# A change to a kernel

A Trainium2 kernel in raw Bass. Each change is traced through the code before it is run; then its result is given, and at the end why.

## The inputs

From the reference program:

~~~python
D_MODEL = 1024
BATCH = 1
SEQ = 256
DEPTH = 2
N_MIXERS = 2
N_SB_LAYERS = (DEPTH + 1) // 2
N_MLA_LAYERS = DEPTH // 2
Q_BLOCK = 128
EPS = 1e-6
SB_HEADS = 16
SB_HEAD_DIM = D_MODEL // SB_HEADS
MLA_HEADS = 16
MLA_Q_LORA = 256
MLA_KV_LORA = 128
MLA_NOPE_DIM = 64
MLA_ROPE_DIM = 32
MLA_V_DIM = 64
ROPE_THETA = 10000.0
D_FF = 2816
FFN_RESIDUAL_WEIGHT = 0.5
N_NORMS_PER_LAYER = 6
N_A_LAYERS = DEPTH // 2
N_B_LAYERS = DEPTH - N_A_LAYERS
M_HEADS = 4
M_DV = D_MODEL // M_HEADS
M_DK = M_DV // 2
M_CHUNK = 64
GATE_CAP = 15.0
M_QK_W = M_HEADS * M_DK
M_V_W = M_HEADS * M_DV
M_IN_COLS = 2 * M_QK_W + 2 * M_V_W + 2 * M_HEADS
M_SPLITS = [M_QK_W, 2 * M_QK_W, 2 * M_QK_W + M_V_W, 2 * M_QK_W + 2 * M_V_W, 2 * M_QK_W + 2 * M_V_W + M_HEADS]
A_HEAD_DIM = 64
A_Q_HEADS = D_MODEL // A_HEAD_DIM
A_KV_HEADS = 4
A_GROUP = A_Q_HEADS // A_KV_HEADS
WINDOW = 128
ROPE_DIM = A_HEAD_DIM // 4
ROPE_THETA_2 = 500000.0
D_FF_2 = 4 * D_MODEL
PLE_DIM = 256
LN_EPS = 1e-5
def setup_inputs(seed=0):
    out = dict(first_inputs(seed))
    for name, value in second_inputs(seed + 1).items():
        if name != "x":
            out[name + "_2"] = value
    return out
def setup_inputs(seed=0):
    import zlib
    import numpy as np
    out = dict(_drawn_inputs(seed))
    spreads = {}
    factors = {'a_b_igate_2': 64.0,
     'a_head_norm_g_2': 36.907,
     'kv_b_2': 8.0,
     'b_b_q_2': 50.167,
     'b_sinks_2': 8.0,
     'b_b_o_2': 4.262,
     'ple_b_gate_2': 8.0}
    for name, (base, spread) in spreads.items():
        noise = np.random.default_rng([zlib.crc32(name.encode()), seed]).standard_normal(out[name].shape)
        drawn = base * np.exp(spread * noise) if base else spread * noise
        out[name] = __import__('jax').numpy.asarray(drawn.astype(out[name].dtype))
    for name, factor in factors.items():
        out[name] = (out[name] * factor).astype(out[name].dtype)
    return out
~~~

## The kernel

This version passes the check below. Parts that the changes do not touch are left out, as marked.

~~~python
from contextlib import ExitStack
import numpy as np
import concourse.bass as bass
from concourse import mybir
F32 = mybir.dt.float32
F32R = mybir.dt.float32r
I32 = mybir.dt.int32
ALU = mybir.AluOpType
ACT = mybir.ActivationFunctionType
AX = mybir.AxisListType
P = 128
S = 256
T = S // P
D = 1024
KD = D // P
BANK = 512
RAW = 2
RING = 4
# ... lines 19 to 23 left out
MG = FF2 // GW
EPS = 1e-6
LN_EPS = 1e-5
HEADS = 16
HD = 64
PAIRS = HEADS // 2
QB = 3 * P
# ... lines 31 to 37 left out
M_DK = 128
# ... lines 39 to 41 left out
ALPHA = 4 ** 0.25
# ... lines 43 to 48 left out
STAGES = ["ffn", "sb", "ffn", "ffn", "mla", "ffn", "mlstm", "mlp", "ple", "swa", "mlp", "ple"]
class Chain:
    def __init__(self, eng, sem):
        self.eng, self.sem, self.n = eng, sem, 0
    def link(self, ins):
        self.n += 1
        ins.then_inc(self.sem, 1)
        self.eng.wait_ge(self.sem, self.n)
    def count(self, ins):
        self.n += 1
        ins.then_inc(self.sem, 1)
def inverse_frequencies(theta, width):
    return (np.float32(theta) ** (-(np.arange(0, width, 2, dtype=np.float32) / np.float32(width)))).astype(np.float32)
def build(nc, a, out):
    ctx = ExitStack()
    with ctx:
        def sb(name, shape, dt=F32):
            return ctx.enter_context(nc.sbuf_tensor(name, shape, dt))
        def sem(name):
            return ctx.enter_context(nc.semaphore(name))
        x = sb("x_rows", [P, T, D])
        xn = sb("scratch_rows", [P, T, D])
# ... lines 71 to 75 left out
        hTh = sb("hidden_high", [P, 3, 2, S], F32R)
        hTl = sb("hidden_low", [P, 3, 2, S], F32R)
        hid = sb("hidden", [P, 3, BANK])
        vec = sb("row_vectors", [P, 3, D])
# ... lines 80 to 84 left out
        stat = sb("stat", [P, 64])
        with nc.sbuf_tensor("work_front", [P, 9216], F32), nc.sbuf_tensor("softplus_halves", [P, 2, 4, QB], F32R) as halves, \
                nc.sbuf_tensor("exact_masks", [P, 4, P], F32R) as sb_masks:
# ... lines 88 to 107 left out
        acc = ctx.enter_context(nc.psum_tensor("acc", [P, T, D], F32))
# ... lines 109 to 115 left out
        unit_done = sem("unit_done")
        x_loaded = [sem(f"x_loaded_{t}") for t in range(T)]
        result = sem("result_ready")
        x_ready = sem("x_ready")
# ... lines 120 to 123 left out
        ident_ready = sem("ident_ready")
        std_ready = sem("root_mean_square_ready")
        eps_ready = sem("eps_ready")
        var_ready = sem("variance_ready")
# ... lines 128 to 133 stand in the diff
        turned = sem("turned")
        turned_high = sem("turned_high_ready")
        turned_kept = sem("turned_kept")
        act_ready = sem("activation_ready")
# ... lines 138 to 143 left out
        dve_chain = sem("dve_chain")
# ... lines 145 to 181 left out
        plan, at = [], 0
# ... lines 183 to 201 left out
        def ring(tensor, u):
            if tensor is raw:
# ... lines 204 to 208 left out
        for name, U, _ in plan:
# ... lines 210 to 216 left out
            k, n = NARROW[u]
            return slot(tensor, u, k)[:, :, 0:n]
        def turned_hidden(groups, j):
# ... lines 220 to 225 stand in the diff
            return U + (r if r < 2 else 2 * r - 2)
        def mlp_down_unit(U, r):
            return U + min(2 * r + 3, r + MG)
# ... lines 229 to 242 left out
        hid_flat = hid.rearrange("p b n -> p (b n)")
# ... lines 244 to 293 left out
        def rope(E, order, rows, sin, cos, n, at, tiles=range(T)):
# ... lines 295 to 300 left out
            for t in tiles:
                c = cos[:, t, :].unsqueeze(1).broadcast_to([P, heads, n])
                s_ = sin[:, t, :].unsqueeze(1).broadcast_to([P, heads, n])
                for dst, src, by in ((0, x1, c), (1, x2, s_), (2, x2, c), (3, x1, s_)):
                    last = E.tensor_tensor(prods[dst][:, t], src[:, t], by, ALU.mult)
# ... lines 306 to 308 left out
            for t in tiles:
                last = E.tensor_tensor(x1[:, t], prods[0][:, t], prods[1][:, t], ALU.subtract)
                order.count(last)
                last = E.tensor_tensor(x2[:, t], prods[2][:, t], prods[3][:, t], ALU.add)
# ... lines 313 to 321 left out
        def _(sp):
# ... lines 323 to 332 left out
            def ffn(U, l, f):
# ... lines 334 to 341 left out
            def mlp(U, l):
# ... lines 343 to 362 left out
            first = slot(raw, 0, 8)
# ... lines 364 to 408 left out
            last = T * (len(STAGES) - 1)
# ... lines 410 to 417 left out
        def _(pool):
# ... lines 419 to 439 left out
            for bias in (causal, window):
                nc.gpsimd.memset(bias[:, :], 0.0).then_inc(pool_chain, 1)
# ... lines 442 to 458 left out
            def mlstm_stage(s, nv):
                if s:
                    pool.wait_ge(x_ready, T * s)
# ... lines 462 to 469 left out
                pool.wait_ge(vec_loaded[nv % 3], 16 * (nv // 3 + 1))
                for t in range(T):
                    pool.wait_ge(ml["o_kept"], t + 1)
                    nc.gpsimd.tensor_tensor(ml_gate[:, t, :], ml_gate[:, t, :], vec[:, nv % 3, :],
                                            ALU.mult).then_inc(ml["gated"], 1)
# ... lines 475 to 482 left out
            def vectors(upto):
                while sent[0] < min(upto, len(VECTORS)):
                    n = sent[0]
                    if n >= 3:
# ... lines 487 to 489 left out
                        else:
                            pool.wait_ge(x_ready, T * (s + 1))
                    v = VECTORS[n][0]
                    pool.dma_start(vec[:, n % 3, 0:v.shape[0]], v.partition_broadcast(P)).then_inc(vec_loaded[n % 3], 16)
# ... lines 494 to 507 left out
        def _(pe):
            def wait_unit(u):
                pe.wait_ge(unit_ready, u + 1)
            def product(dst, left, right, first, last):
                (lh, ll), (rh, rl) = left, right
                nc.tensor.matmul(dst, lh, rh, start=first, stop=False)
                nc.tensor.matmul(dst, lh, rl, start=False, stop=False)
                return nc.tensor.matmul(dst, ll, rh, start=False, stop=last)
            fresh, mix_fresh = [None] * T, [None]
            def turn_half(name, c):
                for t in range(T):
                    pe.wait_ge(mixed, MIXED_AT[name] + T * c + t + 1)
                    for k in range(4 * c, 4 * c + 4):
                        at = (k % 2) * S + t * P
                        mm = nc.tensor.transpose(mix_bank(name, k // 2)[:, at:at + P], xn[:, t, k * P:(k + 1) * P],
# ... lines 523 to 531 stand in the diff
                        mm = nc.tensor.matmul(dst, rows, scales[:, :], start=True, stop=True)
                    else:
                        mm = nc.tensor.transpose(dst, rows, ident[:, :])
                    if k % 2:
                        mm.then_inc(turned, 1)
                fresh[t] = m
            def wait_turned(k, t):
                if fresh[t] is not None and k % 2 == 0:
                    pe.wait_ge(turned_kept, KD * fresh[t] + 4 * t + k // 2 + 1)
                if mix_fresh[0] is not None and k % 2 == 0:
                    pe.wait_ge(mix_kept, KD // 2 * mix_fresh[0] + k // 2 + 1)
                if k >= KD - 2:
                    fresh[t] = mix_fresh[0] = None
            def half_up(u, h, bank):
                wh, wl = slot(whi, u, 8), slot(wlo, u, 8)
                c = slice(h * P, (h + 1) * P)
                for k in range(KD):
                    mm = product(wk[:, bank, h * S:(h + 1) * S], (wh[:, k, c], wl[:, k, c]),
# ... lines 550 to 555 left out
            def joined_half(u, h, bank):
                wh, wl = slot(whi, u, 8), slot(wlo, u, 8)
# ... lines 558 to 570 left out
            def group_rows(u, t, col):
                wh, wl = slot(whi, u, 8), slot(wlo, u, 8)
# ... lines 573 to 593 left out
            def turn_hidden(dst, rows):
                for k in range(2):
                    for t in range(T):
                        mm = nc.tensor.transpose(dst[:, k * S + t * P:k * S + (t + 1) * P], rows(k, t), ident[:, :])
                mm.then_inc(hidden_turned, 1)
# ... lines 599 to 609 stand in the diff
                for t in range(T):
                    mm = down_tile(u, b, t, first, False)
                mm.then_inc(unit_done, 1)
            def last_down(u, hidden, buffers, r, between):
                for t in range(T):
# ... lines 615 to 623 left out
                    if t == 0:
                        mm.then_inc(result, 1)
            def row_tile(u, dst, k0, t, n):
                wh, wl = slot(whi, u, 4), slot(wlo, u, 4)
# ... lines 628 to 633 left out
            def row_product(U, dst, halves=2, n=BANK, last=False, turn_second=None):
                for c in range(halves):
# ... lines 636 to 638 left out
                    elif last and c == halves - 1:
                        for t in range(T):
# ... lines 641 to 646 left out
                            if t == 0:
                                mm.then_inc(result, 1)
# ... lines 649 to 654 left out
            def out_product(U, name, o):
# ... lines 656 to 666 left out
                for t in range(T):
                    for c in range(2):
                        if t == 0:
                            wait_unit(U + 2 + c)
# ... lines 671 to 676 stand in the diff
                def down(r):
                    pe.wait_ge(hidden_ready, H + r + 1)
                    group_down(ffn_units(U, r + 1)[2], r % 2, r == 0)
# ... lines 680 to 682 left out
                turn_hidden(turned_hidden(1, 0), lambda k, t: hid[:, 0, t * GW + k * P:t * GW + (k + 1) * P])
# ... lines 684 to 696 left out
            def mlp(U, H, turn_second, n):
# ... lines 698 to 723 left out
            def sb_stage(U, turn_second):
                row_product(U, lambda t, c: acc[:, t, c * BANK:(c + 1) * BANK], turn_second=turn_second)
                def group(n, half):
# ... lines 727 to 730 left out
                    wh, wl = slot(whi, U + 4 + n, 8), slot(wlo, U + 4 + n, 8)
# ... lines 732 to 737 left out
                def out_tile(u, c, k0, t):
                    wait_unit(u)
                    wh, wl = slot(whi, u, 4), slot(wlo, u, 4)
# ... lines 741 to 780 left out
                halves = iter([(n, half) for n in range(8) for half in range(2)])
# ... lines 782 to 789 left out
                for p in range(PAIRS):
# ... lines 791 to 798 left out
                    groups(behind.get(p, 0))
# ... lines 800 to 810 left out
                mm.then_inc(unit_done, 1)
                for t in range(T):
                    for c in range(2):
# ... lines 814 to 819 stand in the diff
                late = name == "swa"
                def turn_probs(h):
                    pe.wait_ge(sm["probs_ready"], h + 1)
# ... lines 823 to 867 left out
            def mla_stage(U, turn_second):
# ... lines 869 to 874 left out
                def q_tile(u, t, dsts):
                    wait_unit(u)
                    wh, wl = slot(whi, u, 2), slot(wlo, u, 2)
# ... lines 878 to 906 left out
                wh, wl = whi[:, u % RING, :], wlo[:, u % RING, :]
# ... lines 908 to 915 left out
                def v_tile(t):
                    wh, wl = slot(whi, u, HEADS), slot(wlo, u, HEADS)
# ... lines 918 to 948 left out
            def mlstm_stage(U, turn_second, o):
# ... lines 950 to 952 left out
                wh, wl = slot(whi, u, 8), slot(wlo, u, 8)
# ... lines 954 to 1014 left out
            def swa_stage(U, turn_second):
# ... lines 1016 to 1050 left out
                def turn_late():
                    pe.wait_ge(swa_s["roped"], 2)
                    for b in range(2):
                        for e in range(2):
                            for t in range(T):
                                at = BANK + e * S + t * P
# ... lines 1057 to 1059 left out
            def ple_stage(U, n, turn_second):
# ... lines 1061 to 1063 left out
                wh, wl = slot(whi, u, 2), slot(wlo, u, 2)
                for t in range(T):
# ... lines 1066 to 1068 left out
                    for c in range(2):
                        for k in range(2):
                            q = slice(c * BANK, (c + 1) * BANK)
                            dst = acc[:, 0, q] if t else wk[:, c, :]
                            mm = product(dst, (hTh[:, 1, k, r], hTl[:, 1, k, r]),
                                         (wh[:, k, q], wl[:, k, q]), k == 0, k == 1)
# ... lines 1075 to 1079 left out
                nc.tensor.matmul(acc[:, 0, 0:P], ident[:, :], ident[:, :], start=True, stop=True)
            pe.wait_ge(gains_loaded, 48)
            nc.tensor.transpose(acc[:, 1, BANK:BANK + NG], gain_rows[:, :], ident[0:NG, 0:NG]).then_inc(gains_turned, 1)
            m = rows = hidden = outs = 0
# ... lines 1084 to 1090 stand in the diff
                        nc.tensor.transpose(acc[:, 1, BANK:BANK + 4], pos_rows[:, :], ident[0:4, 0:4]).then_inc(pos_turned, 1)
# ... lines 1092 to 1098 stand in the diff
                    turn_rows(0)
                m, rows = m + 1, rows + scaled
                if name == "ffn":
                    ffn(U, hidden, turn_second, between)
# ... lines 1103 to 1107 left out
                if name == "mlp":
                    mlp(U, hidden, turn_second, n)
# ... lines 1110 to 1114 left out
                if name == "ple":
                    ple_stage(U, n, turn_second)
                if name in ("mla", "mlstm", "swa"):
                    out_product(U + STAGE_UNITS[name] - 4, name, outs)
                    outs += 1
        @block.scalar
# ... lines 1121 to 1127 stand in the diff
                    act.wait_ge(unit_done, u - RING + 1)
                A(part(whi, u), part(raw, u), ACT.Copy).then_inc(high_ready, 1)
            def split_to(u):
                while next_unit[0] < min(u, TOTAL):
                    split(next_unit[0])
                    next_unit[0] += 1
            def root_mean_square(src, t, at, half=False):
                sums[0] += 1
                A(xn[:, t, :], src, ACT.Square, accum_out=stat[:, at:at + 1]).then_inc(squared, 1)
# ... lines 1137 to 1142 stand in the diff
                    act.wait_ge(turned, KD * m + 4 * t + b + 1)
                    if gain is None:
                        A(xTh[:, 2 * b:2 * b + 2, r], wk[:, b, t * S:(t + 1) * S].rearrange("p (k s) -> p k s", k=2),
                          ACT.Copy).then_inc(turned_high, 1)
                    else:
                        for k in (2 * b, 2 * b + 1):
                            ins = A(xTh[:, k, r], wk[:, b, t * S + (k % 2) * P:t * S + (k % 2 + 1) * P], ACT.Copy,
                                    scale=gain[:, k:k + 1])
                        ins.then_inc(turned_high, 1)
            def keep_mixed(name, o, pairs):
                for b in pairs:
                    act.wait_ge(mix_turned, KD // 2 * o + b + 1)
                    A(xTh[:, 2 * b:2 * b + 2, :].rearrange("p k s -> p (k s)"), mix_bank(name, b),
                      ACT.Copy).then_inc(mix_high, 1)
            def enter_first(m, gain):
                act.wait_ge(x_loaded[0], 16)
                root_mean_square(x[:, 0, :], 0, 4)
# ... lines 1160 to 1165 left out
                next_unit[0] = 1
                keep_turned(m, gain, 0, range(2, KD // 2))
                split_to(2)
                act.wait_ge(x_loaded[1], 16)
                root_mean_square(x[:, 1, :], 1, 5)
                keep_turned(m, gain, 1)
# ... lines 1172 to 1192 stand in the diff
                for t in range(T):
                    act.wait_ge(var_ready, T * norms + t + 1)
                    A(stat[:, 2 + t:3 + t], stat[:, 11 + 2 * t:12 + 2 * t], ACT.Sqrt,
                      bias=eps[:, 2:3]).then_inc(dev_ready, 1)
# ... lines 1197 to 1200 left out
            def leave_ple(n, U, m):
                act.preload_act_table_set("sigmoid_and_others")
                for t in range(T):
                    act.wait_ge(ple_s["biased"], T * n + t + 1)
                    A(xn[:, t, :], xn[:, t, :], ACT.Sigmoid).then_inc(ple_s["gate"], 1)
# ... lines 1206 to 1211 left out
            def hidden_step(h, back, bank, source, buffer, func, unit, splits, sums):
# ... lines 1213 to 1217 left out
                if sums:
                    act.wait_ge(summed, sums)
                    A(hid[:, buffer, :], source, func).then_inc(act_ready, 1)
                else:
                    A(hid[:, buffer, :], wk[:, bank, :], func).then_inc(act_ready, 1)
# ... lines 1223 to 1226 left out
                A(hTh[:, buffer].rearrange("p k s -> p (k s)"), hid[:, buffer, :], ACT.Copy).then_inc(hidden_high, 1)
                split(splits[-1])
            def open_hidden(U, H, F, func, r):
# ... lines 1230 to 1233 left out
                if r == 1:
                    A(hid[:, 0, :].rearrange("p (t n) -> p t n", t=T), acc[:, :, 0:GW], func).then_inc(act_ready, 1)
                else:
                    for t in range(T):
                        A(hid[:, t, :], acc[:, t, 0:BANK], func).then_inc(act_ready, 1)
                if r == 1:
                    split(U + 4)
                for j in range(r):
                    act.wait_ge(hidden_turned, F + j + 1)
                    A(hTh[:, j].rearrange("p k s -> p (k s)"), turned_hidden(r, j), ACT.Copy).then_inc(hidden_high, 1)
# ... lines 1244 to 1246 left out
            def ffn(U, H, F):
# ... lines 1248 to 1254 left out
            def mlp(U, H, F, n):
                open_hidden(U, H, F, ACT.Relu, 2)
                for r in range(2, MG):
                    up = mlp_up_unit(U, r)
                    last = r == MG - 1
# ... lines 1260 to 1264 left out
                A(hTh[:, 1].rearrange("p k s -> p (k s)"), wk[:, 0, :], ACT.Copy).then_inc(ple_s["high"], 1)
            def sb_stage(U):
# ... lines 1267 to 1270 left out
                def logs(h):
# ... lines 1272 to 1274 left out
                    A(e, e, ACT.Ln, bias=1.0).then_inc(sbs["log_ready"], 1)
# ... lines 1276 to 1307 left out
            def attention(name, o, sm, sink):
# ... lines 1309 to 1314 left out
                for h in range(HEADS):
                    act.wait_ge(sm["max_ready"], h + 1)
                    for t, c in ((0, slice(0, P)), (1, slice(P, QB))):
                        e, at = raised(name, h)[:, c], 2 * head(name, h) + t
# ... lines 1319 to 1332 left out
            def mla_stage(U, o):
                def squares(t):
                    act.wait_ge(*((unit_done, U + 2) if t else (mla_s["in_ready"], 1)))
                    for j, (at, width) in enumerate(((0, Q_LORA), (Q_LORA, KV_LORA))):
                        chain.count(A(xn[:, t, at:at + width], acc[:, t, at:at + width], ACT.Square,
                                      accum_out=stat[:, 16 + 2 * t + j:17 + 2 * t + j]))
                    act.wait_ge(act_chain, chain.n)
                    for j, width in enumerate((Q_LORA, KV_LORA)):
                        A(stat[:, 20 + 2 * t + j:21 + 2 * t + j], stat[:, 16 + 2 * t + j:17 + 2 * t + j], ACT.Sqrt,
                          scale=1.0 / width, bias=eps[:, 0:1]).then_inc(mla_s["squares"], 1)
# ... lines 1343 to 1363 left out
            def mlstm_stage(U, o):
                def keep_q(j):
                    act.wait_ge(unit_done, U + 6 + j)
                    A(ml_q[:, 2 * j:2 * j + 2, :].rearrange("p h s -> p (h s)"), wk[:, 1 + j, :], ACT.Copy,
                      scale=M_DK ** -0.5).then_inc(ml["q_kept"], 1)
                def deviation(p):
                    act.wait_ge(ml["var_ready"], p + 1)
                    A(ml_half[:, 4 * p:4 * p + 4], ml_var[:, 4 * p:4 * p + 4], ACT.Sqrt,
                      bias=eps[:, 2:3]).then_inc(ml["dev_ready"], 1)
# ... lines 1373 to 1377 left out
                A(ML_PRE, ML_PRE, ACT.Tanh, scale=1.0 / GATE_CAP).then_inc(ml["tanh"], 1)
# ... lines 1379 to 1381 left out
                A(ML_LOG, ML_LOG, ACT.Ln, bias=1.0).then_inc(ml["log"], 1)
# ... lines 1383 to 1387 left out
                A(ML_FLOOR, ML_FLOOR, ACT.Exp, scale=-1.0).then_inc(ml["floor_ready"], 1)
# ... lines 1389 to 1406 left out
            act.dma_start(gain_rows[0:12 * KD, :], g.rearrange("l n (k p) -> (l n k) p", p=P)).then_inc(gains_loaded, 16)
            act.dma_start(gain_rows[12 * KD:12 * KD + 2, :],
                          a["mla_q_norm"].rearrange("l (k p) -> (l k) p", p=P)).then_inc(gains_loaded, 16)
            act.dma_start(gain_rows[12 * KD + 2:NG, :], a["mla_kv_norm"]).then_inc(gains_loaded, 16)
# ... lines 1411 to 1413 left out
            for s, (name, U, n) in enumerate(plan + [(None, TOTAL, 0)]):
                scaled = name in ("ffn", "sb", "mla")
# ... lines 1416 to 1454 left out
        def _(dve):
            chain = Chain(dve, dve_chain)
            V = nc.vector
            next_unit = [0]
# ... lines 1459 to 1461 left out
            def split_to(u):
                while next_unit[0] < min(u, TOTAL):
                    split(next_unit[0])
                    next_unit[0] += 1
            def keep_turned(m, gain, t, pairs=range(KD // 2)):
                r = slice(t * P, (t + 1) * P)
                for b in pairs:
                    dve.wait_ge(turned_high, KD * m + 4 * t + b + 1)
                    if gain is None:
                        V.tensor_tensor(xTl[:, 2 * b:2 * b + 2, r], wk[:, b, t * S:(t + 1) * S].rearrange("p (k s) -> p k s", k=2),
                                        xTh[:, 2 * b:2 * b + 2, r].bitcast(F32), ALU.subtract).then_inc(turned_kept, 1)
                    else:
                        for k in (2 * b, 2 * b + 1):
                            ins = V.scalar_tensor_tensor(xTl[:, k, r], wk[:, b, t * S + (k % 2) * P:t * S + (k % 2 + 1) * P],
                                                         gain[:, k:k + 1], xTh[:, k, r].bitcast(F32),
                                                         ALU.mult, ALU.subtract)
                        ins.then_inc(turned_kept, 1)
            def keep_mixed(name, o, pairs):
                for b in pairs:
                    dve.wait_ge(mix_high, KD // 2 * o + b + 1)
# ... lines 1482 to 1488 stand in the diff
            def scale_rows(t):
                wait_std()
                y = stat[:, 32 + t:33 + t]
                chain.link(V.reciprocal(y, stat[:, 6 + t:7 + t]))
                if t == 0:
                    ins = V.tensor_scalar(scales[:, :], ident[:, :], y, None, ALU.mult)
                else:
                    ins = V.tensor_scalar(xn[:, t, :], x[:, t, :], y, None, ALU.mult)
                ins.then_inc(scales_ready, 1)
            def wait_result(s, U, t):
                if t == 0:
                    dve.wait_ge(result, s)
                else:
                    dve.wait_ge(unit_done, U)
            def enter_first(m, gain):
                def first_half(c, after, done):
                    k = slice(4 * c, 4 * c + 4)
                    dve.wait_ge(after, 1)
                    V.tensor_tensor(slot(wlo, 0, 8)[:, k, :], slot(raw, 0, 8)[:, k, :], slot(whi, 0, 8)[:, k, :].bitcast(F32),
                                    ALU.subtract).then_inc(done, 1)
# ... lines 1509 to 1511 left out
                first_half(0, first_high, first_low)
# ... lines 1513 to 1515 left out
                first_half(1, high_ready, unit_ready)
                next_unit[0] = 1
                keep_turned(m, gain, 0, range(2, KD // 2))
                split_to(2)
                scale_rows(1)
# ... lines 1521 to 1535 stand in the diff
                weighted(0)
                inverse(0)
                add(0)
                if scaled:
# ... lines 1540 to 1544 left out
                if scaled:
                    keep_turned(m, gain, 0)
                add(1)
                if scaled:
# ... lines 1549 to 1553 left out
            def keep_hidden(h, buffer, z):
                dve.wait_ge(act_ready, h + 1)
                V.tensor_tensor(hid[:, buffer, :], hid[:, buffer, :], z, ALU.mult).then_inc(hidden_made, 1)
# ... lines 1557 to 1561 left out
            def open_hidden(U, H, r):
                split(U + 3)
                dve.wait_ge(unit_done, U + 2)
                if r == 1:
                    dve.wait_ge(act_ready, H + 1)
                    e = hid[:, 0, :].rearrange("p (t n) -> p t n", t=T)
                    V.tensor_tensor(e, e, acc[:, :, GW:2 * GW], ALU.mult).then_inc(hidden_made, 1)
                else:
                    for t in range(T):
                        dve.wait_ge(act_ready, H + t + 1)
                        V.tensor_tensor(hid[:, t, :], hid[:, t, :], acc[:, t, 0:BANK], ALU.mult).then_inc(hidden_made, 1)
# ... lines 1573 to 1582 left out
            def ffn(U, H):
                open_hidden(U, H, 1)
                for r in range(1, FG):
                    gate, up, _ = ffn_units(U, r)
                    dve.wait_ge(unit_done, gate + 1)
                    add_halves(hid[:, r % 2, :], 0).then_inc(summed, 1)
# ... lines 1589 to 1603 left out
            def mlp(U, H, n):
# ... lines 1605 to 1619 left out
                V.tensor_tensor(hTl[:, 1].rearrange("p k s -> p (k s)"), wk[:, 0, :],
                                hTh[:, 1].rearrange("p k s -> p (k s)").bitcast(F32), ALU.subtract).then_inc(ple_s["kept"], 1)
            def sb_stage(U):
                def keep_q(j):
                    dve.wait_ge(unit_done, U + 5 + 2 * j)
                    V.tensor_scalar(sb_q[:, 2 * j:2 * j + 2, :].rearrange("p j s -> p (j s)"), sb_rows(2 * j),
                                    HD ** -0.5, None, ALU.mult).then_inc(sbs["q_kept"], 1)
# ... lines 1627 to 1677 left out
            def attention(name, o, U, sm, scale, bias, sink, after_two):
                slots = 4 if sink else 3
                def raise_scores(h):
# ... lines 1681 to 1683 left out
                    ins = V.scalar_tensor_tensor(raised(name, h), wk[:, h % 2, 0:QB], scale, bias[:, :], ALU.mult, ALU.add)
# ... lines 1685 to 1714 left out
                def outputs(c):
# ... lines 1716 to 1722 left out
                    for t in range(T):
                        ins = V.tensor_tensor(xn[:, t, c * BANK:(c + 1) * BANK].rearrange("p (h w) -> p h w", w=HD),
# ... lines 1725 to 1743 left out
            def mla_stage(U, outs):
                k_rows = xn[:, :, 3 * P + NOPE:3 * P + MLA_W]
                def rows(t):
# ... lines 1747 to 1789 left out
            def mlstm_stage(U, outs):
# ... lines 1791 to 1812 left out
                for h in range(M_HEADS):
# ... lines 1814 to 1817 left out
                    V.scalar_tensor_tensor(e[:, S:QB], minus_m[:, P:S], ml_cols[:, 0, 1, h:h + 1], ml_bound[:, S:QB],
                                           ALU.add, ALU.min).then_inc(ml["bounded"], 1)
# ... lines 1820 to 1829 left out
                def normalize(p):
# ... lines 1831 to 1837 left out
                    dve.wait_ge(dve_chain, chain.n)
# ... lines 1839 to 1845 left out
                    V.tensor_tensor(var, var, den, ALU.mult).then_inc(ml["var_ready"], 1)
# ... lines 1847 to 1855 left out
                    for t in range(T):
                        for h in (2 * p, 2 * p + 1):
                            c, j = slice(h * M_DV, (h + 1) * M_DV), T * h + t
                            ins = V.tensor_scalar(xn[:, t, c], xn[:, t, c], ml_scale[:, j:j + 1], None, ALU.mult)
                            ins.then_inc(mixed, 1) if h % 2 else chain.count(ins)
# ... lines 1861 to 1864 left out
                for h in range(M_HEADS):
                    dve.wait_ge(ml["decay_ready"], h + 1)
                    dve.wait_ge(ml["scores_ready"], h + 1)
                    V.tensor_tensor(ml_scores[:, h, :], wk[:, h, 0:QB], ml_decay[:, h, :],
                                    ALU.mult).then_inc(ml["weights_ready"], 1)
# ... lines 1870 to 1880 left out
            def swa_stage(U, outs, nv):
                split_to(U + 4)
                dve.wait_ge(unit_done, U + 2)
                dve.wait_ge(vec_loaded[nv % 3], 16 * (nv // 3 + 1))
                for t in range(T):
                    ins = V.tensor_tensor(swa_kv[:, t, :], acc[:, t, BANK:D], vec[:, nv % 3, 0:BANK], ALU.add)
# ... lines 1887 to 1889 left out
                dve.wait_ge(vec_loaded[nv % 3], 16 * (nv // 3 + 1))
                def keep_rows(c):
                    dve.wait_ge(unit_done, U + 4 + 2 * c)
                    n = slice(c * BANK, (c + 1) * BANK)
                    for t in range(T):
                        ins = V.tensor_tensor(swa_q[:, t, 8 * c:8 * c + 8, :].rearrange("p (i e) w -> p e i w", e=2),
                                              acc[:, t, n].rearrange("p (e i w) -> p e i w", e=2, w=HD),
                                              vec[:, nv % 3, n].rearrange("p (e i w) -> p e i w", e=2, w=HD), ALU.add)
                        if t == 0:
                            chain.count(ins)
                    ins.then_inc(swa_s["rows_kept_v"], 1)
                keep_rows(0)
                dve.wait_ge(dve_chain, chain.n)
# ... lines 1903 to 1908 left out
                dve.wait_ge(sinks_loaded, 16)
                chain.link(V.tensor_scalar(minus_sinks[:, :], sinks[:, :], -1.0, None, ALU.mult))
                attention("swa", outs, U, swa_s, HD ** -0.5, window, True, lambda: keep_rows(1))
# ... lines 1912 to 1926 stand in the diff
                    chain.link(V.scalar_tensor_tensor(row, row, mean_var[:, 0:1], vec[:, nv % 3, :], ALU.subtract, ALU.mult))
# ... lines 1928 to 1939 stand in the diff
                split_to(U + 3)
            def add_bias(bias):
                dve.wait_ge(vec_loaded[bias % 3], 16 * (bias // 3 + 1))
                for t in range(T):
                    chain.link(V.scalar_tensor_tensor(x[:, t, :], x[:, t, :], ALPHA, vec[:, bias % 3, :], ALU.mult, ALU.add))
            def leave_ple(s, U, n, nv, m):
                dve.wait_ge(vec_loaded[nv % 3], 16 * (nv // 3 + 1))
                for t in range(T):
                    if t == 0:
                        dve.wait_ge(result, s)
                    else:
                        dve.wait_ge(unit_done, U - 1)
                    V.tensor_tensor(xn[:, t, :], acc[:, t, :], vec[:, nv % 3, :], ALU.add).then_inc(ple_s["biased"], 1)
# ... lines 1953 to 1962 left out
                def add(t):
                    V.tensor_tensor(x[:, t, :], x[:, t, :], xn[:, t, :], ALU.add).then_inc(x_ready, 1)
                chain.link(times(0))
                add(0)
                if U == TOTAL:
                    dve.wait_ge(ple_s["gate"], T * n + 2)
                    for c, done in enumerate((half_ready, x_ready)):
# ... lines 1970 to 1975 left out
                        V.tensor_tensor(x[:, 1, q], x[:, 1, q], xn[:, 1, q], ALU.add).then_inc(done, 1)
# ... lines 1977 to 2011 left out
            for s, (name, U, n) in enumerate(plan + [(None, TOTAL, 0)]):
                scaled = name in ("ffn", "sb", "mla")
# ... lines 2014 to 2064 left out
~~~

## The check

Each version is built for the chip and then run in the instruction-level simulator with its race detector on. The run must end, and the outputs must be finite and agree with the reference within bounds. A version can fail by a data race, a semaphore race, a deadlock, NaN or inf, wrong values, a read of memory that it has not written, or a refusal by the build. The simulator fills memory that was never written with NaN and refuses most reads of bytes that still belong to an earlier tile. The race detector takes semaphore waits and drains, with what follows from them, as order. Queue order serves between TensorE's matmuls and transposes, except in the row-tile case below; on another engine it does not order a compute instruction's write after an earlier compute instruction's read, whatever the distance. It also counts as data races, when nothing orders them, two engines on one PSUM bank and 32-partition quadrant, reads included; two matmuls from different row tiles of one tiling mode into one bank and quadrant; and two Pool instructions in which different Q7 cores both read or both write the same 16 partitions, the cores being counted from each operand's start partition. A wait on an engine's compute instruction covers its earlier compute instructions. Most reads of SBUF or PSUM bytes last written under another tensor's name are refused, padding included.

## Change 1, to the kernel above

~~~diff
--- before.py
+++ after.py
@@ -128,6 +128,10 @@
         dev_ready = sem("deviation_ready")
         scales_ready = sem("rms_scales_ready")
         squared = sem("result_squared")
+        half_squared = sem("first_half_squared")
+        half_sum = sem("first_half_mean")
+        half_result = sem("result_first_half_ready")
+        x_half = sem("x_first_half_ready")
         mix_turned = sem("mixed_turned")
         mix_high = sem("mixed_turned_high")
         mix_kept = sem("mixed_turned_kept")
@@ -220,6 +224,18 @@
             return acc[:, 0, BANK:D] if groups == 1 else wk[:, 2 + j, :]
         def joined(b):
             return wk[:, b:b + 2, :].rearrange("p h (c s) -> p h s c", c=2)
+        HALF_AT, X_HALF_AT = [0], [0, 0]
+        for name in STAGES:
+            HALF_AT.append(HALF_AT[-1] + {"ffn": T, "mlp": T, "ple": 0}.get(name, 1))
+            X_HALF_AT.append(X_HALF_AT[-1] + (0 if name == "ple" else T))
+        def half_done(s, U, t):
+            if t and STAGES[s - 1] not in ("ffn", "mlp"):
+                return unit_done, U - 1
+            return half_result, HALF_AT[s - 1] + t + 1
+        def whole_done(s, U, t):
+            return (unit_done, U) if t else (result, s)
+        def column_half(c):
+            return slice(c * BANK, (c + 1) * BANK)
         def ffn_units(U, r):
             return U + max(3 * r - 1, 0), U + max(3 * r, 1), U + 3 * r + 1
         def mlp_up_unit(U, r):
@@ -523,9 +539,14 @@
                                                  ident[:, :])
                         if t == T - 1 and k % 2:
                             mm.then_inc(mix_turned, 1)
-            def turn(m, src, ready, t, scaled=False):
-                pe.wait_ge(*ready(t))
+            def turn(m, src, ready, t, scaled=False, first_half=None):
+                if first_half is None:
+                    pe.wait_ge(*ready(t))
+                else:
+                    pe.wait_ge(x_half, first_half + t + 1)
                 for k in range(KD):
+                    if first_half is not None and k == KD // 2:
+                        pe.wait_ge(*ready(t))
                     dst = wk[:, k // 2, t * S + (k % 2) * P:t * S + (k % 2 + 1) * P]
                     rows = (xn if scaled and t else src)[:, t, k * P:(k + 1) * P]
                     if scaled and t == 0:
@@ -599,11 +620,12 @@
             def down_tile(u, b, t, first, last):
                 wh, wl = slot(whi, u, 2), slot(wlo, u, 2)
                 r = slice(t * P, (t + 1) * P)
-                for k in range(2):
-                    for c in range(2):
-                        n = slice(c * BANK, (c + 1) * BANK)
-                        mm = product(acc[:, t, n], (hTh[:, b, k, r], hTl[:, b, k, r]),
-                                     (wh[:, k, n], wl[:, k, n]), first and k == 0, last and k == 1)
+                for k, c in ((0, 0), (1, 0), (0, 1), (1, 1)) if last else ((0, 0), (0, 1), (1, 0), (1, 1)):
+                    n = slice(c * BANK, (c + 1) * BANK)
+                    mm = product(acc[:, t, n], (hTh[:, b, k, r], hTl[:, b, k, r]),
+                                 (wh[:, k, n], wl[:, k, n]), first and k == 0, last and k == 1)
+                    if last and (k, c) == (1, 0):
+                        mm.then_inc(half_result, 1)
                 return mm
             def group_down(u, b, first):
                 wait_unit(u)
@@ -671,6 +693,8 @@
                         mm = row_tile(U + 2 + c, acc[:, t, c * BANK:(c + 1) * BANK], 4, t, BANK)
                         if t == T - 1:
                             mm.then_inc(unit_done, 1)
+                        elif c == 0:
+                            mm.then_inc(half_result, 1)
                     if t == 0:
                         mm.then_inc(result, 1)
             def ffn(U, H, turn_second, between):
@@ -814,6 +838,8 @@
                         mm = out_tile(U + 14 + c, c, 4, t)
                         if t == T - 1:
                             mm.then_inc(unit_done, 1)
+                        elif c == 0:
+                            mm.then_inc(half_result, 1)
                     if t == 0:
                         mm.then_inc(result, 1)
             def attention(name, sm, scores, between, turn_late=None):
@@ -1084,7 +1110,8 @@
             for s, (name, U, n) in enumerate(plan):
                 scaled = name in ("ffn", "sb", "mla")
                 def turn_rows(t, m=m, s=s, rows=rows, scaled=scaled):
-                    turn(m, x, lambda t: (scales_ready, T * rows + t + 1) if scaled else (x_ready, T * s - 1 + t), t, scaled)
+                    turn(m, x, lambda t: (scales_ready, T * rows + t + 1) if scaled else (x_ready, T * s - 1 + t), t, scaled,
+                         None if scaled or STAGES[s - 1] == "ple" else X_HALF_AT[s])
                 def turn_second(turn_rows=turn_rows, s=s):
                     if s == 0:
                         pe.wait_ge(pos_made, 1)
@@ -1092,7 +1119,7 @@
                     turn_rows(1)
                 def between(s=s, m=m):
                     if plan[s + 1][0] == "mlstm":
-                        turn(m + 1, x, lambda t: (x_ready, T * (s + 1) - 1 + t), 0)
+                        turn(m + 1, x, lambda t: (x_ready, T * (s + 1) - 1 + t), 0, False, X_HALF_AT[s + 1])
                 if name == "ple":
                     pe.wait_ge(ple_s["kept"], n + 1)
                 if name != "mlstm":
@@ -1121,7 +1148,7 @@
         def _(act):
             chain = Chain(act, act_chain)
             A = nc.scalar.activation
-            next_unit, sums, first_sums = [0], [0], [0]
+            next_unit, sums, first_sums, halves = [0], [0], [0], [0]
             def split(u):
                 act.wait_ge(landed[raw_at[u]], 16 * raw_turn[u])
                 if u >= RING:
@@ -1137,6 +1164,20 @@
                 act.wait_ge(squared, sums[0])
                 A(stat[:, at + 2:at + 3], stat[:, at:at + 1], ACT.Sqrt, scale=(4.0 if half else 1.0) / D,
                   bias=eps[:, 1:2] if half else eps[:, 0:1]).then_inc(std_ready, 1)
+            def square_halves(t, src, waits, at, scale):
+                for c in range(2):
+                    act.wait_ge(*waits[c])
+                    if c == 0:
+                        A(xn[:, t, column_half(c)], src[:, column_half(c)], ACT.Square,
+                          accum_out=stat[:, 34 + at:35 + at]).then_inc(half_squared, 1)
+                    else:
+                        sums[0] += 1
+                        A(xn[:, t, column_half(c)], src[:, column_half(c)], ACT.Square, accum_out=stat[:, at:at + 1]).then_inc(squared, 1)
+                halves[0] += 1
+                act.wait_ge(squared, sums[0])
+                act.wait_ge(half_sum, halves[0])
+                A(stat[:, at + 2:at + 3], stat[:, at:at + 1], ACT.Sqrt, scale=scale / D,
+                  bias=stat[:, 40 + at:41 + at]).then_inc(std_ready, 1)
             def keep_turned(m, gain, t, pairs=range(KD // 2)):
                 r = slice(t * P, (t + 1) * P)
                 for b in pairs:
@@ -1172,21 +1213,21 @@
                 split_to(3)
             def leave_rms(s, half, U, m, gain, scaled):
                 act.preload_act_table_set("sqrt_and_others")
-                act.wait_ge(result, s)
-                root_mean_square(acc[:, 0, :], 0, 0, half)
+                def result_square(t):
+                    square_halves(t, acc[:, t, :], (half_done(s, U, t), whole_done(s, U, t)), t, 4.0 if half else 1.0)
+                def row_square(t):
+                    square_halves(t, x[:, t, :], ((x_half, X_HALF_AT[s] + t + 1), (x_ready, T * s - 1 + t)), 4 + t, 1.0)
+                result_square(0)
                 if scaled:
-                    act.wait_ge(x_ready, T * s - 1)
-                    root_mean_square(x[:, 0, :], 0, 4)
+                    row_square(0)
                 else:
                     keep_turned(m, gain, 0)
-                act.wait_ge(unit_done, U)
-                root_mean_square(acc[:, 1, :], 1, 1, half)
+                result_square(1)
                 if scaled:
                     keep_turned(m, gain, 0)
                 split_to(U + 3)
                 if scaled:
-                    act.wait_ge(x_ready, T * s)
-                    root_mean_square(x[:, 1, :], 1, 5)
+                    row_square(1)
                 keep_turned(m, gain, 1)
             def leave_norm(norms, U, m):
                 act.preload_act_table_set("sqrt_and_others")
@@ -1482,7 +1523,7 @@
                     V.tensor_tensor(xTl[:, 2 * b:2 * b + 2, :].rearrange("p k s -> p (k s)"), mix_bank(name, b),
                                     xTh[:, 2 * b:2 * b + 2, :].rearrange("p k s -> p (k s)").bitcast(F32),
                                     ALU.subtract).then_inc(mix_kept, 1)
-            stds = [0]
+            stds, means = [0], [0]
             def wait_std():
                 stds[0] += 1
                 dve.wait_ge(std_ready, stds[0])
@@ -1521,15 +1562,29 @@
                 keep_turned(m, gain, 1)
                 positions_turned()
                 split_to(3)
+            def mean_first(at, scale):
+                means[0] += 1
+                dve.wait_ge(half_squared, means[0])
+                V.tensor_scalar(stat[:, 40 + at:41 + at], stat[:, 34 + at:35 + at], scale / D, scale * EPS,
+                                ALU.mult, ALU.add).then_inc(half_sum, 1)
             def leave_rms(s, U, nv, m, gain, scaled, ahead):
                 dve.wait_ge(vec_loaded[nv % 3], 16 * (nv // 3 + 1))
                 def weighted(t):
-                    wait_result(s, U, t)
-                    dve.wait_ge(squared, stds[0] + 1)
-                    chain.count(V.tensor_tensor(xn[:, t, :], acc[:, t, :], vec[:, nv % 3, :], ALU.mult))
+                    for c, done in enumerate((half_done, whole_done)):
+                        n = column_half(c)
+                        dve.wait_ge(*done(s, U, t))
+                        if c == 0:
+                            mean_first(t, 4.0 if STAGES[s - 1] == "ffn" else 1.0)
+                        else:
+                            dve.wait_ge(squared, stds[0] + 1)
+                        chain.count(V.tensor_tensor(xn[:, t, n], acc[:, t, n], vec[:, nv % 3, n], ALU.mult))
                 def add(t):
-                    V.scalar_tensor_tensor(x[:, t, :], xn[:, t, :], stat[:, 8 + t:9 + t], x[:, t, :],
-                                           ALU.mult, ALU.add).then_inc(x_ready, 1)
+                    for c, ready in enumerate((x_half, x_ready)):
+                        n = column_half(c)
+                        V.scalar_tensor_tensor(x[:, t, n], xn[:, t, n], stat[:, 8 + t:9 + t], x[:, t, n],
+                                               ALU.mult, ALU.add).then_inc(ready, 1)
+                    if scaled:
+                        mean_first(4 + t, 1.0)
                 def inverse(t):
                     wait_std()
                     chain.link(V.reciprocal(stat[:, 8 + t:9 + t], stat[:, 2 + t:3 + t]))
@@ -1912,15 +1967,16 @@
             def leave_norm(s, U, norms, nv, bias, m):
                 for n in (nv, nv + 1):
                     dve.wait_ge(vec_loaded[n % 3], 16 * (n // 3 + 1))
-                def add(t):
-                    wait_result(s, U, t)
-                    return V.scalar_tensor_tensor(x[:, t, :], x[:, t, :], ALPHA if bias is None else 1.0, acc[:, t, :],
+                def add(t, c):
+                    dve.wait_ge(*(half_done, whole_done)[c](s, U, t))
+                    n = column_half(c)
+                    return V.scalar_tensor_tensor(x[:, t, n], x[:, t, n], ALPHA if bias is None else 1.0, acc[:, t, n],
                                                   ALU.mult, ALU.add)
+                def half_stats(t, c):
+                    return V.bn_stats(stat[:, 40 + 12 * t + 6 * c:46 + 12 * t + 6 * c], x[:, t, column_half(c)])
                 def normalize(t):
                     row = x[:, t, :]
                     halves = stat[:, 40 + 12 * t:52 + 12 * t]
-                    chain.count(V.bn_stats(halves[:, 0:6], row[:, 0:BANK]))
-                    chain.link(V.bn_stats(halves[:, 6:12], row[:, BANK:D]))
                     mean_var = stat[:, 10 + 2 * t:12 + 2 * t]
                     V.bn_aggr(mean_var, halves).then_inc(var_ready, 1)
                     dve.wait_ge(var_ready, T * norms + t + 1)
@@ -1928,12 +1984,20 @@
                     dve.wait_ge(dev_ready, T * norms + t + 1)
                     y = stat[:, 8 + t:9 + t]
                     chain.link(V.reciprocal(y, stat[:, 2 + t:3 + t]))
-                    V.scalar_tensor_tensor(row, row, y, vec[:, (nv + 1) % 3, :], ALU.mult, ALU.add).then_inc(x_ready, 1)
-                chain.link(add(0))
+                    for c, ready in enumerate((x_half, x_ready)):
+                        n = column_half(c)
+                        V.scalar_tensor_tensor(row[:, n], row[:, n], y, vec[:, (nv + 1) % 3, n], ALU.mult, ALU.add).then_inc(ready, 1)
+                for c in range(2):
+                    chain.link(add(0, c))
+                    chain.link(half_stats(0, c))
                 normalize(0)
-                chain.count(add(1))
+                for c in range(2):
+                    chain.count(add(1, c))
                 keep_turned(m, None, 0)
                 split_to(U + 2)
+                dve.wait_ge(dve_chain, chain.n)
+                for c in range(2):
+                    chain.count(half_stats(1, c))
                 dve.wait_ge(dve_chain, chain.n)
                 normalize(1)
                 keep_turned(m, None, 1)
~~~

### Trace

1. The hunks, in order.
 - Four semaphores are new: `half_squared`, `half_sum`, `half_result`, `x_half`.
 - Tables `HALF_AT` and `X_HALF_AT` are new, with `half_done`, `whole_done` and `column_half`.
 - PE `turn` may start on `x_half` and waits on `ready(t)` at k=4.
 - `down_tile` with `last` runs column half 0 to its end first and increments `half_result`; `out_product` and the sb output do likewise for t=0.
 - `turn_rows` and `between` pass `X_HALF_AT`.
 - ACT gains `square_halves`, using stat 34+at, at, 40+at and xn halves; `leave_rms` uses it.
 - DVE gains `mean_first`; `weighted` and `add` go by halves.
 - `leave_norm` adds, takes statistics and stores by halves.

2. Is `HALF_AT` right? Stages give ffn 2, sb 1, ffn 2, ffn 2, mla 1, ffn 2, mlstm 1, mlp 2, ple 0, swa 1, mlp 2, so `HALF_AT` starts 0,2,3,5,7,8,10,11,13,13,14. Leaving stage 0 (s=1) waits for 1 and 2. Leaving sb (s=2) waits for 3 at t=0, and for `unit_done, U - 1` at t=1. Leaving the last mlp (s=11) waits for 15 and 16. In `out_product`, c=0 at t=T-1 raises `unit_done` to U-1 and c=1 raises it to U, so these counts agree. In `last_down` the inner lines are left out; its two tiles with `last` give the two increments that the table needs.

3. Is `X_HALF_AT` right? The list starts `[0, 0]`, so s=1 waits from 0, s=2 from 2, s=6 from 10. After ple (s=9) the turn gets None, and leaving ple increments nothing. For s=10 the base is 16: stages 0..7 give 16 and ple none. For the mlstm entry, `X_HALF_AT[s + 1]` with s=5 gives 10, as needed.

4. Reordered products: normal order is (0,0),(0,1),(1,0),(1,1); last order (0,0),(1,0),(0,1),(1,1). Each column half keeps k=0 before k=1. A half is `BANK`=512 fp32, 2 KiB, so each accumulates in its own bank, and `stop` still sits on k=1. Matmuls complete in program order, and the increment is on the product itself, the form that the Trainium skill's PSUM page requires for completion.

5. Does a reader meet PE or another reader in one bank? ACT squares half 0 after `half_result`, when PE has moved to half 1, another bank. DVE reads half 0 only after `mean_first`, whose `dve.wait_ge(half_squared, means[0])` follows ACT's read. DVE reads half 1 after `squared, stds[0] + 1`. For the first transition, enter_first left two stds, so that is 3, ACT's third increment of `squared`. The same waits order ACT's scratch write to xn before DVE's product there.

6. Do `halves` and `means` pair? ACT scaled order: result 0, row 0, result 1, row 1. DVE: `weighted(0)` takes mean 1, `add(0)` mean 2, `weighted(1)` mean 3 and `add(1)` mean 4, provided the left-out lines call `weighted(1)` between the adds, as the retained std order requires. Columns: 34,35,38,39 and 40,41,44,45, inside `stat`'s 64. The later bn statistics reuse 40..63; ACT's bias read is closed by DVE's wait on `std_ready`. The sum is scale·S2/D + scale·S1/D + scale·EPS, which is the old value, with 4 for ffn.

7. Chains: `weighted` counts two products; `inverse` links and waits for the whole chain before `add` reads xn. ACT's row squares overwrite xn half 0 only after `x_half`, half 1 after `x_ready`, both raised by the DVE reads of those halves. `scale_rows(1)` writes xn after `std_ready`, so ACT's writes are done.

8. Can `mean_first(5)` inside `add(1)` hang? It waits for ACT's first half of `row_square(1)`, which comes after `split_to(U + 3)` on ACT. ACT's split of U+2 waits for its raw load; with `RAW = 2` that load may need DVE's split of U. Were DVE to split U only after `add(1)`, ACT and DVE would wait on each other. The earlier code blocked at `scale_rows(1)` on the same ACT square, so any DVE split already ahead of that point matters. The line after `add(1)` is `if scaled:`, and its body and the use of `ahead` are left out, as are the raw slots and the ends of the ffn and attention stages. A body opening with `scale_rows(1)` would make the new wait no stricter; one opening with `split_to` could hang. This stays open.

9. PE `turn`: k=0..3 read x half 0 after `x_half`, k=4.. after `x_ready`. DVE does not rewrite half 0 in that transition. wk reuse is ordered by the same DVE queue position, since the first half of `add` follows all earlier DVE work, and the wait covers earlier instructions.

10. `leave_norm`: t=0 links add and statistics per half. For t=1 both adds are counted, a chain wait precedes `half_stats(1, c)`, and another precedes `normalize(1)`, whose in-place write therefore follows the reads. The columns 40+12t+6c fill 40..63 exactly. `bn_aggr` reads all four groups after the chain waits. x is not read by PE at that time: `half_done` covers PE's earlier transposes.

11. Weighing: counts, banks, columns and hazards close. The riskiest new access is DVE's read of acc half 0 beside ACT, closed by `dve.wait_ge(half_squared, means[0])`. The one remaining danger is the hang of step 8, which no printed line establishes. The forecast is a pass, with deadlock as the main alternative.

Verdict before the run: it passes the check (chance of passing: 60 in 100).

### Result

The version passed the check. It also gave the right result on a Trainium2 chip.

## Why change 1 passed

A near version failed with a data race:

~~~text
PsumBankConflict: PSUM bank conflict (core 0): Activation READ(acc) and the earlier DVE READ(acc) both use PSUM bank 0, partitions 0-31, and nothing orders them: the earlier instruction is DVE instruction #115 and engine Activation is only synchronized with DVE instructions through #113.
Prior Instruction I-12455 : DVE TensorTensor wait:S[result_first_half_ready]>=1 out=[dt.float32@scratch_rows_set:[[2048, 128], [1, 512]]] in=[dt.float32@acc_set:[[2048, 128], [1, 512]], dt.float32@row_vectors_set:[[3072, 128], [1, 512]]] op=AluOpType.mult  update:S[dve_chain]++1
[cut]
~~~

From that version to this one (the hunks that bear on the fault; one other is left out):

~~~diff
--- before.py
+++ after.py
@@ -1165,13 +1165,13 @@
                 A(stat[:, at + 2:at + 3], stat[:, at:at + 1], ACT.Sqrt, scale=(4.0 if half else 1.0) / D,
                   bias=eps[:, 1:2] if half else eps[:, 0:1]).then_inc(std_ready, 1)
-            def square_halves(src, waits, at, scale):
+            def square_halves(t, src, waits, at, scale):
                 for c in range(2):
                     act.wait_ge(*waits[c])
                     if c == 0:
-                        A(hid[:, 2, :], src[:, column_half(c)], ACT.Square,
+                        A(xn[:, t, column_half(c)], src[:, column_half(c)], ACT.Square,
                           accum_out=stat[:, 34 + at:35 + at]).then_inc(half_squared, 1)
                     else:
                         sums[0] += 1
-                        A(hid[:, 2, :], src[:, column_half(c)], ACT.Square, accum_out=stat[:, at:at + 1]).then_inc(squared, 1)
+                        A(xn[:, t, column_half(c)], src[:, column_half(c)], ACT.Square, accum_out=stat[:, at:at + 1]).then_inc(squared, 1)
                 halves[0] += 1
                 act.wait_ge(squared, sums[0])
@@ -1574,7 +1574,9 @@
                         n = column_half(c)
                         dve.wait_ge(*done(s, U, t))
-                        chain.count(V.tensor_tensor(xn[:, t, n], acc[:, t, n], vec[:, nv % 3, n], ALU.mult))
                         if c == 0:
                             mean_first(t, 4.0 if STAGES[s - 1] == "ffn" else 1.0)
+                        else:
+                            dve.wait_ge(squared, stds[0] + 1)
+                        chain.count(V.tensor_tensor(xn[:, t, n], acc[:, t, n], vec[:, nv % 3, n], ALU.mult))
                 def add(t):
                     for c, ready in enumerate((x_half, x_ready)):
~~~

The likeliest break was bank 0 of `acc`, which ACT squares and DVE multiplies by `vec` at the same time. `mean_first`'s `dve.wait_ge(half_squared, means[0])`, now issued ahead of the half-0 product, holds DVE until ACT's half-0 square has completed. For half 1 the line is `dve.wait_ge(squared, stds[0] + 1)`: in the first transition stds is 2, so it waits for the third increment of `squared`.

The near version issued the product first, after a wait on `half_result` but none on ACT's square. The message shows this: DVE I-12455 waits `S[result_first_half_ready]>=1`, reads `acc`, writes scratch rows, and meets an Activation read of bank 0. The Activation instruction is not named; it is likely the half-0 square, released by the same value 1. Its half-1 product also lacked the `squared` wait; no message shows that conflict.

The deciding rule, from the message and the Trainium skill's PSUM page, is that two engines on one bank and quadrant need an order, reads against reads included. The page reports wrong data on the chip; the near version there is not run.

For the result squares, the move of ACT's scratch from `hid` to `xn` is safe through the same two waits, since DVE's product overwrites that half. The row squares write `xn` only after `x_half` and `x_ready`, which DVE's reads of those halves raise.

The trace in hindsight. The forecast was right. Step 5 decided it: it named `dve.wait_ge(half_squared, means[0])` and `squared, stds[0] + 1`, and covered ACT's scratch write into `xn`. Recounts agree: the `HALF_AT` waits are 1, 2 at s=1, 3 at s=2, and 15, 16 at s=11; the `X_HALF_AT` bases are 0, 2, 10 and 16; the statistics fill columns 40 to 63. One clause is false: step 10 says that `bn_aggr` reads all four groups, but each call reads only the two groups of its own row tile, `stat[:, 40 + 12 * t:52 + 12 * t]`. Step 9 names only `add` as the source of `x_half`; in `leave_norm` the store at the end of `normalize` raises it, and that store also follows the earlier DVE work, so the conclusion stands.

Step 2's two increments from `last_down`, step 6's placing of `weighted(1)`, and step 8 rested on left-out lines. The result settles step 8's doubt about `mean_first(5)` and `split_to`: no hang occurred, though the lines that prevent it are not printed.

To carry over. When a PSUM result is consumed by halves on two engines, check for each bank that the second reader waits on the first reader's completion, not merely on the matmul's. If the first reader's scratch becomes the second's output, check that the same wait covers that write.
